# A change to a kernel

A Trainium2 kernel in Tile. Each change is traced through the code before it is run; then its result is given, and at the end why.

## The inputs

From the reference program:

~~~python
D_MODEL = 2048
BATCH = 1
SEQ = 256
DEPTH = 1
GRID_W = 64
WIN_H = 8
WIN_W = 16
Q_BLOCK = 128
HEAD_DIM = 128
NA_WIDTH = D_MODEL // 2
NA_HEADS = NA_WIDTH // HEAD_DIM
SSM_WIDTH = D_MODEL // 4
SSM_CH = 16
SSM_GROUPS = SSM_WIDTH // SSM_CH
SSM_STATE = 64
MEM_WIDTH = D_MODEL // 4
MEM_HEADS = 4
MEM_HEAD_DIM = MEM_WIDTH // MEM_HEADS
N_MEM = 256
MIX_WIDTH = NA_WIDTH + SSM_WIDTH + MEM_WIDTH
IN_WIDTH = 3 * NA_WIDTH + SSM_WIDTH + MEM_WIDTH
D_FF = 4 * D_MODEL
EPS = 1e-6
DT_MIN = 1e-3
DT_MAX = 1e-1
LAM_RE_MAX = -1e-4
kernel_name = "hybrid_natten_s5_memory_block"
_first_inputs = setup_inputs
_narrow_inputs = setup_inputs
~~~

The reference program's inputs, by name, type and shape:

~~~text
x: float32 [1, 256, 2048]
mem: float32 [1, 256, 2048]
norm_mix_pre: float32 [1, 2048]
w_in: float32 [1, 2048, 4096]
na_rpb: float32 [1, 8, 15, 31]
ssm_lam_re: float32 [1, 2, 32, 64]
ssm_lam_im: float32 [1, 2, 32, 64]
ssm_log_dt: float32 [1, 2, 32]
ssm_b_re: float32 [1, 2, 32, 64, 16]
ssm_b_im: float32 [1, 2, 32, 64, 16]
ssm_c_re: float32 [1, 2, 32, 16, 64]
ssm_c_im: float32 [1, 2, 32, 16, 64]
ssm_d: float32 [1, 32, 16]
w_glu: float32 [1, 512, 512]
b_glu: float32 [1, 512]
mem_norm: float32 [1, 2048]
w_mem_kv: float32 [1, 2048, 1024]
out_norm_na: float32 [1, 1024]
out_norm_ssm: float32 [1, 512]
out_norm_mem: float32 [1, 512]
w_out: float32 [1, 2048, 2048]
norm_mix_post: float32 [1, 2048]
norm_mlp_pre: float32 [1, 2048]
w_ff1: float32 [1, 2048, 8192]
w_ff2: float32 [1, 8192, 2048]
norm_mlp_post: float32 [1, 2048]
~~~

## The kernel

This version passes the check below. Parts that the changes do not touch are left out, as marked.

~~~python
import math
from contextlib import ExitStack
import numpy as np
import concourse.bass as bass
import concourse.tile as tile
from concourse import mybir
from concourse._compat import with_exitstack
from concourse.masks import make_identity
F32 = mybir.dt.float32
F32R = mybir.dt.float32r
I32 = mybir.dt.int32
AF = mybir.ActivationFunctionType
ALU = mybir.AluOpType
AX = mybir.AxisListType
PSUM = bass.MemoryType.PSUM
S = 256
D = 2048
KT = D // 128
DFF = 4 * D
GRID_W = 64
WIN_H = 8
WIN_W = 16
NAH = 8
# ... lines 24 to 29 stand in the diff
G1 = 6
HALF = DFF // 2 // 128
LASTK = 12
MARGIN = 200.0
MARGIN1 = 1200.0
NORM_ACT = 0
SH_V = 1e9
SH_G = 500.0
BACK_V, BACK_G, BACK_A = 2600.0, 4000.0, 2200.0
WARM0, WARM1 = 7, 10
GLU_AT = 1
V_PRE, V_MEM, V_NA, V_SSM, V_MO, V_POST, V_MLP, V_BGLU, V_D, NV = 0, 16, 32, 40, 44, 48, 64, 80, 84, 88
def plan():
    p = []
    def k_outer(m, cols, rows=KT):
        for k in range(rows):
            p.extend((m, k, c) for c in cols)
    def out_outer(m, cols, ks):
        for c in cols:
# ... lines 49 to 51 left out
    for cols in (range(4), range(4, 8)):
        for k in range(KT - 2, KT):
            p.extend(("w_mem_kv", k, c) for c in cols)
# ... lines 55 to 76 left out
def stream(mats):
    p = plan()
    out = np.empty((len(p) // CH, 128, CH, 128), np.float32)
    flat = {n: w.reshape(w.shape[0] // 128, 128, w.shape[1] // 128, 128) for n, w in mats.items()}
    for i, (m, k, c) in enumerate(p):
        out[i // CH, :, i % CH, :] = flat[m][k, :, c, :]
    return out.reshape(len(p) // CH, 128, CH * 128)
@with_exitstack
def hybrid_kernel(ctx: ExitStack, tc: tile.TileContext, A: dict, out: bass.AP, dbg=None):
    nc = tc.nc
    ctx.enter_context(tc.manual_schedule())
    mult, add, sub = ALU.mult, ALU.add, ALU.subtract
    clk = dict(V=0.0, G=0.0, A=0.0, E=0.0)
    chain = [None, 0.0]
    def book(e, cost):
        t = max(clk[e], clk["E"])
# ... lines 93 to 97 left out
    class Engine:
        def __init__(self, e, raw):
            self.e, self.raw = e, raw
        def __getattr__(self, name):
            f = getattr(self.raw, name)
            e = self.e
            def call(o, *a, **kw):
# ... lines 105 to 107 left out
                if e == "E":
# ... lines 109 to 117 left out
                elif e == "A":
# ... lines 119 to 127 left out
    V, G, ACT, PE = (Engine(e, r) for e, r in zip("VGAE", (nc.vector, nc.gpsimd, nc.scalar, nc.tensor)))
    const = ctx.enter_context(tc.tile_pool(name="const", bufs=1))
    wpool = ctx.enter_context(tc.tile_pool(name="wpool", bufs=3))
    small = ctx.enter_context(tc.tile_pool(name="small", bufs=4))
    ps = ctx.enter_context(tc.tile_pool(name="ps", bufs=1, space=PSUM))
    def acc():
        return ps.tile([128, 512], F32, name="acc", tag="bank", bufs=6)
    def att():
        return ps.tile([128, 512], F32, name="att", tag="bank", bufs=6)
    def big():
        return ps.tile([128, 1024], F32, name="big", tag="big", bufs=1)
    def tt(eng, o, a, b, op):
        eng.tensor_tensor(o, a, b, op=op)
    def stt(o, a, s, b, op0, op1):
        V.scalar_tensor_tensor(o, a, s, b, op0=op0, op1=op1)
    def ts(o, a, s1, op0, s2=None, op1=None, eng=None):
        if op1 is None:
            (eng or V).tensor_scalar(o, a, s1, None, op0=op0)
        else:
            (eng or V).tensor_scalar(o, a, s1, s2, op0=op0, op1=op1)
    def act(o, i, f=AF.Copy, **kw):
        ACT.activation(o, i, f, **kw)
# ... lines 150 to 156 stand in the diff
    nc.scalar.dma_start(vecs, A["vecs"])
    dummy = small.tile([128, 2], F32, name="dummy", bufs=1)
    act(dummy, BD[:, 0, 0:2], AF.Exp)
    lam = const.tile([128, 3, 32], F32, name="lam")
    nc.scalar.dma_start(lam, A["lam"])
    def keep_warm(p, n):
        for _ in range(n):
            PE.matmul(p[:, 0:128], BD[:, 0, :], BD[:, 1, :], start=True, stop=True, skip_group_check=True)
    keep_warm(acc(), WARM0)
    ident = const.tile([128, 128], F32, name="ident")
    make_identity(nc, ident)
    ones = const.tile([128, 2], F32, name="ones")
# ... lines 169 to 174 stand in the diff
    BACK = dict(V=BACK_V, G=BACK_G, A=BACK_A)
    def spawn(gen, pri=1, uses="VA", after=None):
        i = sum(1 for t in tasks if t[0] <= pri)
        tasks.insert(i, [pri, gen, clk[after] + MARGIN + MARGIN1 if after else clk["E"], uses])
        return gen
    def live(gen):
        return any(t[1] is gen for t in tasks)
    def step(t):
        chain[:] = ["", clk["E"]]
        try:
            more = next(t[1])
            t[2] = clk["E"] if more or not chain[0] else chain[1] + (MARGIN1 if t[0] <= 1 else 0.0)
# ... lines 187 to 191 left out
    def tick():
        for t in list(tasks):
            more = t[2] <= clk["E"]
            while more and all(clk[e] - clk["E"] < BACK[e] for e in t[3]):
                more = step(t)
    def drain(g):
        while live(g):
            me = next(t for t in tasks if t[1] is g)
            was = dict(clk)
            clk["E"] = max(clk["E"], me[2])
            step(me)
            if clk == was:
# ... lines 204 to 206 left out
                if clk == was:
                    clk["E"] += 500.0
    def after(ns):
        t = clk["E"] + ns
        while clk["E"] < t:
            yield
    def wait_for(g):
        while live(g):
            yield
    wsrc = A["w"]
# ... lines 217 to 222 left out
    class W:
        raw = {}
# ... lines 225 to 231 left out
    def w_dma(upto):
        while W.nd <= min(upto, NCHUNK - 1):
            c = W.nd
            for f in before_dma.pop(c, ()):
                f()
            W.raw[c] = wpool.tile([128, CH * 128], F32, name="wraw", tag="wraw", bufs=3)
            for a, b in zip(cuts(c), cuts(c)[1:]):
                nc.sync.dma_start(W.raw[c][:, a:b], wsrc[c][:, a:b])
            W.nd += 1
    def conv_high(c):
# ... lines 242 to 245 left out
        W.con[c] = tuple((hold[0] if keep else wpool).tile([128, CH * 128], F32R, name=n, tag=n, bufs=keep or 3)
                         for n in ("wh", "wl"))
        if c:
            act(W.con[c][0], W.raw[c])
    def conv_low(c):
        h, l = W.con[c]
        r = W.raw.pop(c)
        for a, b in zip(cuts(c), cuts(c)[1:]):
            if c == 0:
                act(h[:, a:b], r[:, a:b])
            tt(V, l[:, a:b], r[:, a:b], h[:, a:b].bitcast(F32), sub)
        W.end[c] = max(clk["A"], clk["V"])
        w_dma(c + PREF)
    def w_conv(upto):
        while W.nv <= min(upto, NCHUNK - 1):
            conv_high(W.nv)
            conv_low(W.nv)
            W.nv += 1
    def take(n):
        if W.pos == CH:
            if W.cur >= 0:
                del W.con[W.cur]
            W.cur += 1
            W.pos = 0
            w_conv(min(W.cur + AHEAD + max(0, min(4, W.cur + 11 - NCHUNK)), W.cap))
            if W.cur > 0:
                tick()
        elif W.pos == CH // 2:
            tick()
        h, l = W.con[W.cur]
        clk["E"] = max(clk["E"], W.end[W.cur])
        a, b = W.pos * 128, (W.pos + n) * 128
        W.pos += n
        return h[:, a:b], l[:, a:b]
    def mm3(o, wh, wl, xh, xl, start, stop):
        PE.matmul(o, wh, xh, start=start, stop=False, skip_group_check=True)
        PE.matmul(o, wh, xl, start=False, stop=False, skip_group_check=True)
        PE.matmul(o, wl, xh, start=False, stop=stop, skip_group_check=True)
    def mm_tok(o, fh, fl, wh, wl, start, stop):
        PE.matmul(o, fh, wh, start=start, stop=False, skip_group_check=True)
        PE.matmul(o, fh, wl, start=False, stop=False, skip_group_check=True)
        PE.matmul(o, fl, wh, start=False, stop=stop, skip_group_check=True)
    def rms(srcs, inv, name, bank=att, bcast=True, root=None, copy=True):
        v = small.tile([128, 2], F32, name="rv", tag="rv")
        if isinstance(srcs, list):
            p = bank()
            for i, s in enumerate(srcs):
                for t in range(2):
                    PE.matmul(p[:, t:t + 1], s[:, t * 128:(t + 1) * 128], ones[:, 0:1], start=(i == 0 and t == 0),
                              stop=(i == len(srcs) - 1), skip_group_check=True)
            ts(v, p[:, 0:2], inv, mult, EPS, add)
        else:
            V.tensor_reduce(v, srcs, axis=AX.X, op=add)
            ts(v, v, inv, mult, EPS, add)
        r = const.tile([128, 2], F32, name="rs_" + name)
# ... lines 301 to 307 left out
        for t in range(2):
            PE.matmul(p[:, 256 + t * 128:256 + (t + 1) * 128], r[:, t:t + 1].to_broadcast([128, 128]), ident,
                      start=True, stop=True, skip_group_check=True)
        if not copy:
            return r, p[:, 256:512]
        b = const.tile([128, 256], F32, name="rb_" + name, tag="rb", bufs=3)
# ... lines 314 to 316 left out
    def run(g):
        while True:
# ... lines 319 to 322 left out
    def rsqrt(r, v):
# ... lines 324 to 326 left out
        ts(h, v.bitcast(I32), 1, ALU.logical_shift_right)
        ts(y.bitcast(I32), h, -1.0, mult, 1597463007.0, add)
        ts(v, v, 0.5, mult)
        for i in range(3):
            tt(V, t, y, y, mult)
            stt(t, t, 1.0 if i < 2 else -1.0, v, mult, mult)
            stt(r if i == 2 else y, t, -1.5 if i < 2 else 1.5, y, add, mult)
    def rsqrt_pool(r, v):
# ... lines 335 to 337 left out
        tt(G, y, v, mhalf[:, 0:n], ALU.pow)
        tt(V, t, y, y, mult)
        stt(t, t, -0.5, v, mult, mult)
        stt(r, t, 1.5, y, add, mult)
# ... lines 342 to 344 left out
    a2 = A2.enter_context(tc.tile_pool(name="a2", bufs=1, side="right"))
# ... lines 346 to 349 left out
    def x_in(k0, k1):
        q = k0 // 8
        if q not in xst:
            xst[q] = a2.tile([128, 8, 256], F32, name="xst", tag="AB", bufs=2)
        nc.sync.dma_start(xst[q][:, k0 - 8 * q:k1 - 8 * q, :], A["xT"][:, k0:k1, :])
    def m_in(q):
        mst[q] = a1.tile([128, 4, 256], F32, name="mst", tag="xst", bufs=2)
        nc.sync.dma_start(mst[q], A["memT"][:, 4 * q:4 * q + 4, :])
    def sumsq(name, src, eng=None, **kw):
        if name not in sums:
            sums[name] = a1.tile([128, 256], F32, name="sum_" + name, tag="sums", bufs=2)
            act(sums[name], src, AF.Square, **kw)
            return
        q = a1.tile([128, 256], F32, name="sq", tag="sq", bufs=2)
        act(q, src, AF.Square, **kw)
        tt(G, sums[name], sums[name], q, add)
    def x_prep(k):
        src = xst[k // 8][:, k % 8, :]
        split(xH[:, k, :], xL[:, k, :], src, col(V_PRE, k))
    tokst, part = {}, {}
    TOK = D // 2
    def tok_in(name, i):
        tokst[name, i] = a1.tile([128, TOK], F32, name="tokst", tag="v", bufs=2)
        t, h = i // 2, i % 2
        nc.sync.dma_start(tokst[name, i], A[name][:, t, h * TOK:(h + 1) * TOK])
# ... lines 375 to 381 left out
    def m_prep(k):
        src = mst[k // 4][:, k % 4, :]
        m = a1.tile([128, 2, 256], F32R, name="memS", tag="asb", bufs=4)
        memS[k] = m
        split(m[:, 0, :], m[:, 1, :], src, col(V_MEM, k))
    def at(table, c, f, *a):
        table.setdefault(c, []).append(lambda: f(*a))
# ... lines 389 to 393 left out
            at(before_dma, c, x_in, k, k + 2)
        at(before_conv, c, x_prep, k)
        at(before_conv, 16 + k, m_prep, k)
    for q in range(4):
        at(before_dma, 10 + 2 * q if q < 2 else 14 + 4 * q, m_in, q)
        at(before_dma, 6 + 2 * q, tok_in, "xt", q)
        at(before_conv, 8 + 2 * q, tok_sum, "xt", q)
        at(before_dma, 16 + 2 * q, tok_in, "mt", q)
        at(before_conv, 18 + 2 * q, tok_sum, "mt", q)
# ... lines 403 to 410 stand in the diff
        lam_ops.append(lambda: ts(o, a, s1, op0, s2, op1, eng=G))
    def gt(o, a, b, op):
        lam_ops.append(lambda: tt(G, o, a, b, op))
    def horner(p, x, cs):
        gs(p, x, cs[0], mult, cs[1], add)
        for c in cs[2:]:
            gt(p, p, x, mult)
            gs(p, p, c, add, 1.0, mult)
    def nearest(k, x, f):
        gs(k, x, f, mult, 12582912.0, add)
        gs(k, k, -12582912.0, add, 1.0, mult)
    def minus(r, x, k, parts, t):
        for i, c in enumerate(parts):
            gs(t, k, -c, mult, 0.0, add)
            gt(r, x if i == 0 else r, t, add)
    def exp32(o, x):
        t, n, r = s32("t"), s32("k"), s32("r")
        ni = small.tile([128, 32], I32, name="eni", tag="eni", bufs=1)
        gs(o, x, 88.0, ALU.min, -87.0, ALU.max)
        nearest(n, o, 1.4426950408889634)
        minus(r, o, n, (0.693359375, -2.12194440054690583e-4), t)
        gs(ni, n, 127.0, add, 8388608.0, mult)
        horner(t, r, [1.0 / math.factorial(i) for i in range(7, 0, -1)] + [1.0])
        gt(o, t, ni.bitcast(F32), mult)
    lam_ops = []
    def lam_list():
        LR, LI, LD = lam[:, 0, :], lam[:, 1, :], lam[:, 2, :]
        dt, mag = s32("dt"), s32("mag")
        exp32(dt, LD)
        gs(lr, LR, LAM_RE_MAX, ALU.min, 3.0e38, ALU.min)
        gt(mag, lr, dt, mult)
        exp32(mag, mag)
        gt(th, LI, dt, mult)
        k, r, y, sn, cs, t = s32("k"), s32("r"), s32("y"), s32("sn"), s32("cs"), s32("t")
        q, c, s = s32("q"), s32("c"), s32("s")
        nearest(k, th, 2 / math.pi)
        minus(r, th, k, (1.5703125, 4.837512969970703125e-4, math.pi / 2 - 1.5703125 - 4.837512969970703125e-4), t)
# ... lines 448 to 451 left out
        gt(sn, t, r, add)
        horner(cs, y, [(-1.0) ** i / math.factorial(2 * i) for i in range(6, 0, -1)] + [1.0])
        nearest(q, k, 0.25)
        gs(t, q, -4.0, mult, 0.0, add)
        gt(k, k, t, add)
        gt(q, k, k, mult)
        gs(y, q, 1.0, ALU.is_equal, 1.0, mult)
        gt(k, k, y, mult)
        gs(y, q, 0.0, ALU.is_equal, 1.0, mult)
        gs(q, q, 4.0, ALU.is_equal, 1.0, mult)
        gt(y, y, q, sub)
        gt(c, cs, y, mult)
        gt(t, sn, k, mult)
        gt(c, c, t, sub)
        gt(s, sn, y, mult)
        gt(t, cs, k, mult)
# ... lines 468 to 474 stand in the diff
        gt(den, den, t, add)
        lam_ops.append(lambda: V.reciprocal(den, den))
        gs(r, lbr, -1.0, add, 1.0, mult)
        gt(a, r, lr, mult)
        gt(b, lbi, LI, mult)
        gt(a, a, b, add)
        gt(cfr, a, den, mult)
        gt(a, lbi, lr, mult)
        gt(b, r, LI, mult)
# ... lines 484 to 655 stand in the diff
        act(t, t, AF.Tanh, scale=math.sqrt(2.0 / math.pi))
        yield
        stt(yg[:, ut, :], t, 1.0, y, add, mult)
        if dbg:
# ... lines 660 to 700 stand in the diff
        yHL["H"] = a2.tile([128, 4, 256], F32R, name="yH", tag="AB", bufs=2)
        yHL["L"] = a2.tile([128, 4, 256], F32R, name="yL", tag="AB", bufs=2)
        half = const.tile([128, 1], F32, name="half")
        V.memset(half, 0.5)
        for ut in range(4):
            split(yHL["H"][:, ut, :], yHL["L"][:, ut, :], yg[:, ut, :], half)
            yield True
    def att_task(qk, vt, bias, hl, name, gcol):
        q, k = qk[:, 0, :], qk[:, 1, :]
        p = att()
        for t in range(2):
            PE.matmul(p[:, t * 256:(t + 1) * 256], q[:, t * 128:(t + 1) * 128], k, start=True, stop=True,
                      skip_group_check=True)
        P = a1.tile([128, 2, 256], F32, name="P", tag="asb", bufs=4)
        Pf = P.rearrange("p a b -> p (a b)")
        if bias is None:
            ts(Pf, p, -SCALE, mult)
        else:
            stt(Pf, p, -SCALE, bias.rearrange("p a b -> p (a b)"), mult, sub)
        mn = small.tile([128, 2], F32, name="mn", tag="mn")
        sm = small.tile([128, 2], F32, name="sm", tag="sm")
        V.tensor_reduce(mn, P, axis=AX.X, op=ALU.min)
        for t in range(2):
            act(P[:, t, :], P[:, t, :], AF.Exp, bias=mn[:, t:t + 1], scale=-1.0, accum_out=sm[:, t:t + 1])
        yield
        V.reciprocal(sm, sm)
        for t in range(2):
            if NORM_ACT:
                act(P[:, t, :], P[:, t, :], AF.Copy, scale=sm[:, t:t + 1])
            else:
                ts(P[:, t, :], P[:, t, :], sm[:, t:t + 1], mult)
        yield
        p = att()
        for kt in range(2):
            for t in range(2):
                PE.transpose(p[:, kt * 256 + t * 128:kt * 256 + (t + 1) * 128], P[:, t, kt * 128:(kt + 1) * 128],
                             ident)
# ... lines 738 to 740 left out
        p = att()
        for kt in range(2):
            PE.matmul(p[:, 0:256], vt[:, kt, :], PT[:, kt, :], start=(kt == 0), stop=(kt == 1),
                      skip_group_check=True)
        if gcol is None:
            act(hl, p[:, 0:256])
        else:
            split(hl[0], hl[1], p[:, 0:256], gcol)
        sumsq(name, p[:, 0:256])
# ... lines 750 to 761 stand in the diff
        st_rx["t"], st_rx["b"] = yield from rms(part["xt"], 1.0 / D, "x")
    pu = big()
    pq = [att(), att()]
    def g0out(o):
        return pu[:, o * 256:(o + 1) * 256] if o < 4 else pq[(o - 4) // 2][:, (o % 2) * 256:(o % 2) * 256 + 256]
    for k in range(KT):
        if k == 13:
            rx = spawn(rx_task(), pri=1)
        for o in range(8):
            wh, wl = take(1)
            mm3(g0out(o), wh, wl, xH[:, k, :], xL[:, k, :], start=(k == 0 and o % 2 == 0), stop=(k == KT - 1))
    qkm = a1.tile([128, MEMH, 2, 256], F32, name="qkm")
    drain(rx)
    def g0_evac():
        b = st_rx["b"]
        tt(V, uT, pu.rearrange("p (a b) -> p a b", a=4), b[:, None, :].to_broadcast([128, 4, 256]), mult)
        for j in range(2):
            tt(V, qkm[:, 2 * j:2 * j + 2, 0, :], pq[j].rearrange("p (a b) -> p a b", a=2),
# ... lines 780 to 789 stand in the diff
            if q == 1:
                yield
        ssm_done.append(1)
        if dbg:
            dbg("uT", uT.rearrange("p a b -> p (a b)"))
        yield
    ge = spawn(g0_evac(), pri=1)
    def rm_task():
        st_rx["mt"], st_rx["mb"] = yield from rms(part["mt"], 1.0 / D, "m")
# ... lines 799 to 806 left out
    def mem_v(k):
        wh, wl = take(4)
        m = memS[k]
        for t in range(2):
            s = slice(t * 128, (t + 1) * 128)
            mm_tok(pv[t], m[:, 0, s], m[:, 1, s], wh, wl, start=(k == 0), stop=(k == KT - 1))
    for k in range(KT):
        if k == 12:
            rm = spawn(rm_task(), pri=1)
# ... lines 816 to 829 left out
    for j in range(2):
        tt(V, qkm[:, 2 * j:2 * j + 2, 1, :], pk[j].rearrange("p (a b) -> p a b", a=2),
           st_rx["mb"][:, None, :].to_broadcast([128, 2, 256]), mult)
    for t in range(2):
        act(vm[:, t, :], pv[t], AF.Copy, scale=st_rx["mt"][:, t:t + 1])
    def mem_task():
        for h in range(MEMH):
            yield from att_task(qkm[:, h], vm[:, :, h * 128:(h + 1) * 128], None, (mixm[:, 0, h, :], mixm[:, 1, h, :]),
                                "mo", col(V_MO, h))
        st_rx["mo"], _ = yield from rms([sums["mo"]], 1.0 / 512, "mo", bcast=False)
    mt = spawn(mem_task(), pri=1, after="V")
    naT = []
    biasT = {}
    def load_bias(h):
        biasT[h] = a1.tile([128, 2, 256], F32, name="bias", tag="xst", bufs=2)
        nc.sync.dma_start(biasT[h], A["bias"][h])
    for g in range(2):
        pv2 = [acc(), acc()]
        for k in range(KT):
            wh, wl = take(4)
            for t in range(2):
                s = slice(t * 128, (t + 1) * 128)
                mm_tok(pv2[t], xH[:, k, s], xL[:, k, s], wh, wl, start=(k == 0), stop=(k == KT - 1))
        vt = a1.tile([128, 2, 512], F32, name="v", tag="v", bufs=2)
        for t in range(2):
            act(vt[:, t, :], pv2[t], AF.Copy, scale=rsX[:, t:t + 1])
        for h in range(4 * g, 4 * g + 4):
# ... lines 857 to 864 left out
            tt(V, qk, pp.rearrange("p (a b) -> p a b", a=2), rbX[:, None, :].to_broadcast([128, 2, 256]), mult)
            hh = h % 4
            naT.append(spawn(att_task(qk, vt[:, :, hh * 128:(hh + 1) * 128], biasT[h], yna[:, h, :], "na", None),
                             pri=1, after="V"))
    drain(mt)
    acc1 = a1.tile([128, 2, D], F32, name="acc1", tag="x16", bufs=2)
    mixn = a1.tile([128, 2, NAH, 256], F32R, name="mixn", tag="x16", bufs=2)
    def na_fin():
        for h in range(NAH):
            yield from wait_for(naT[h])
            split(mixn[:, 0, h, :], mixn[:, 1, h, :], yna[:, h, :], col(V_NA, h))
            yield
    def na_rms():
        yield from wait_for(nf)
        st_rx["na"], _ = yield from rms([sums["na"]], 1.0 / 1024, "na", bcast=False)
    nf = spawn(na_fin(), pri=1)
    nr = spawn(na_rms(), pri=1)
    def out_group(mh, ml, n):
        po = [acc(), acc()]
        for k in range(n):
            wh, wl = take(4)
            for t in range(2):
                s = slice(t * 128, (t + 1) * 128)
                mm_tok(po[t], mh[:, k, s], ml[:, k, s], wh, wl, start=(k == 0), stop=(k == n - 1))
        return po
    def quarter(o):
        return slice(o * 512, (o + 1) * 512)
    for o in range(4):
        po = out_group(mixm[:, 0], mixm[:, 1], 4)
        for t in range(2):
            act(acc1[:, t, quarter(o)], po[t], AF.Copy, scale=st_rx["mo"][:, t:t + 1])
    drain(nf)
    mixs = {}
    def glu():
        yH, yL = yHL["H"], yHL["L"]
# ... lines 900 to 913 left out
                t = a2.tile([128, 256], F32, name="gt", tag="gt", bufs=1)
# ... lines 915 to 923 left out
        return spawn(fin(), pri=0)
    def post1(o, po):
        yield from wait_for(nr)
# ... lines 927 to 977 left out
    pt = []
# ... lines 979 to 981 left out
    W.cap = W.cur + 2
# ... lines 983 to 986 left out
    for t, c, _ in parts:
# ... lines 988 to 1001 left out
    V.tensor_reduce(v1, s1, axis=AX.X, op=add)
# ... lines 1003 to 1032 left out
    def ff1(p, wh, wl, k, start, stop):
        PE.matmul(p[:, 0:512], wh, hs[:, k].rearrange("p a b -> p (a b)"), start=start, stop=False,
                  skip_group_check=True)
# ... lines 1036 to 1047 left out
    W.cap = NCHUNK
# ... lines 1049 to 1072 left out
    C = ExitStack()
# ... lines 1074 to 1078 left out
    def load_g3(o):
        g3t[o] = cp.tile([128, 512], F32, name="g3", tag="g3", bufs=2)
        nc.sync.dma_start(g3t[o], A["g3"][:, o * 512:(o + 1) * 512].to_broadcast([128, 512]))
    fs = small.tile([128, 2, 4], F32, name="fs", bufs=1)
    def f_evac(p, o):
# ... lines 1084 to 1086 left out
        stt(f, r, 0.0, r, ALU.max, mult)
        yield
        act(fH[:, o, :], f)
        tt(V, fL[:, o, :], f, fH[:, o, :].bitcast(F32), sub)
    def g1_evac():
        for o in range(G1):
            yield from f_evac(pg[o], o)
            yield
    s3 = small.tile([128, 2, 4], F32, name="s3", bufs=1)
    def x1_task():
# ... lines 1097 to 1101 left out
        V.tensor_reduce(vb, s3, axis=AX.X, op=add)
        ts(vb, vb, 1.0 / D, mult, EPS, add)
# ... lines 1104 to 1106 left out
    def fin_pre():
        load_g3(3)
        tt(V, r22, rt, rt, mult)
        stt(r24, r22, 1.0 / D, r22, mult, mult)
        V.tensor_reduce(vb, fs[:, :, 0:3], axis=AX.X, op=add)
        tt(V, vb, vb, r24, mult)
        ts(vb, vb, EPS, add)
    def fin(t, p):
        s = slice(t, t + 1)
        f, q = (cp.tile([128, 512], F32, name=n, tag=n, bufs=2) for n in ("fr", "ff"))
        act(q, p, AF.Square, accum_out=fs[:, t, 3:4])
        stt(v[:, s], fs[:, t, 3:4], r24[:, s], vb[:, s], mult, add)
        tt(V, f, p, g3t[3], mult)
        tt(G, y[:, s], v[:, s], mhalf[:, s], ALU.pow)
        tt(V, tn[:, s], y[:, s], y[:, s], mult)
        stt(tn[:, s], tn[:, s], -0.5, v[:, s], mult, mult)
        tt(G, y[:, s], y[:, s], r22[:, s], mult)
        stt(r[:, s], tn[:, s], 1.5, y[:, s], add, mult)
        c = slice(512, 1024)
        act(facc[:, t, c], facc[:, t, c], AF.Copy, scale=r[:, s])
        tt(G, facc[:, t, c], facc[:, t, c], x1[:, t, c], add)
        for o in (0, 2, 3, 1):
            c = slice(o * 512, (o + 1) * 512)
            if o != 1:
                stt(facc[:, t, c], facc[:, t, c] if o < 3 else f, r[:, s], x1[:, t, c], mult, add)
            nc.sync.dma_start(out[t, :, c], facc[:, t, c])
    fe = []
    ge = spawn(g1_evac(), 2)
    for half in range(2):
        o0 = G1 if half == 0 else 0
        for o in range(o0, HALF):
            if half == 0 and o == o0 + 10:
# ... lines 1139 to 1145 left out
            fe.append(spawn(f_evac(pp, o), 1))
        drain(fe[-1])
        if half == 0:
            xt = spawn(x1_task(), 3, "VA")
        else:
            drain(xt)
            B.close()
            E = ExitStack()
            hold.append(E.enter_context(tc.tile_pool(name="hp", bufs=1, side="right")))
        for o in range(4):
            if o < 3:
                po = [acc(), acc()]
            else:
                if half == 0:
                    plast = [big()[:, 0:512], acc()]
# ... lines 1161 to 1165 left out
            for k in range(HALF):
                wh, wl = take(4)
                for t in range(2):
# ... lines 1169 to 1171 left out
                    s = slice(t * 128, (t + 1) * 128)
                    mm_tok(po[t], fH[:, k, s], fL[:, k, s], wh, wl, start=(s0 and k == 0), stop=(s1 and k == HALF - 1))
            c = slice(o * 512, (o + 1) * 512)
# ... lines 1175 to 1181 left out
            if o < 3:
                for t in range(2):
                    if half == 0:
                        act(facc[:, t, c], po[t])
                    else:
                        tt(V, facc[:, t, c], po[t], facc[:, t, c], add)
                        q = cp.tile([128, 512], F32, name="ff", tag="ff", bufs=2)
                        act(q, facc[:, t, c], AF.Square, accum_out=fs[:, t, o:o + 1])
                        tt(G, facc[:, t, c], facc[:, t, c], g3t[o][:, :], mult)
        if half == 0:
            fH = cp.tile([128, HALF, 256], F32R, name="fH", tag="fH")
            fL = cp.tile([128, HALF, 256], F32R, name="fL", tag="fL")
# ... lines 1194 to 1200 stand in the diff
    def fmajor(a):
        return np.ascontiguousarray(a.T.reshape(KT, 128, a.shape[0]).transpose(1, 0, 2))
    def cols(v):
        return v.reshape(-1, 128).T
    A = {}
    A["w"] = stream({n: f(n) for n in ("w_in", "w_mem_kv", "w_glu", "w_out", "w_ff1", "w_ff2")})
    A["xT"] = fmajor(I["x"][0][PERM])
    A["memT"] = fmajor(I["mem"][0])
    A["vecs"] = np.ascontiguousarray(np.concatenate(
        [cols(f(n)) for n in ("norm_mix_pre", "mem_norm", "out_norm_na", "out_norm_ssm", "out_norm_mem",
                              "norm_mix_post", "norm_mlp_pre", "b_glu")] + [cols(f("ssm_d").reshape(-1))], axis=1))
    A["xt"] = np.ascontiguousarray(I["x"][0][PERM].reshape(2, 128, D).transpose(1, 0, 2))
    A["mt"] = np.ascontiguousarray(I["mem"][0].reshape(2, 128, D).transpose(1, 0, 2))
    A["post"] = np.ascontiguousarray(f("norm_mix_post").reshape(1, D))
    A["g3"] = np.ascontiguousarray(f("norm_mlp_post").reshape(1, D))
    def per_state(v):
        return v.reshape(2, 4, 4, 2, 64).transpose(3, 4, 1, 0, 2).reshape(128, 32)
# ... lines 1218 to 1235 stand in the diff
    r, c = t // GRID_W, t % GRID_W
    r0, c0 = np.clip(r - kh // 2, 0, rows - kh), np.clip(c - kw // 2, 0, GRID_W - kw)
    inside = ((r[None] >= r0[:, None]) & (r[None] < r0[:, None] + kh)
              & (c[None] >= c0[:, None]) & (c[None] < c0[:, None] + kw))
    dr = np.clip(r[None] - r[:, None] + WIN_H - 1, 0, 2 * WIN_H - 2)
    dc = np.clip(c[None] - c[:, None] + WIN_W - 1, 0, 2 * WIN_W - 2)
    b = np.where(inside[None], f("na_rpb")[:, dr, dc], np.float32(MASKED))
    b = b[:, PERM][:, :, PERM].reshape(NAH, 2, 128, S).transpose(0, 2, 1, 3)
    A["bias"] = np.ascontiguousarray(b.astype(np.float32, copy=False))
    return A
def kernel(**inputs):
    import concourse.bacc as bacc
    from concourse.bass_utils import run_bass_kernel_spmd
    arrays = {f"in_{k}_dram": v for k, v in arrange(inputs).items()}
    nc = bacc.Bacc("TRN2", target_bir_lowering=False, num_devices=1)
    A = {k[3:-5]: nc.dram_tensor(k, v.shape, mybir.dt.from_np(v.dtype), kind="ExternalInput").ap()
         for k, v in arrays.items()}
    out = nc.dram_tensor("out_0_dram", (2, 128, D), F32, kind="ExternalOutput").ap()
    with tile.TileContext(nc) as tc:
# ... lines 1255 to 1258 stand in the diff
~~~

## The check

Each version is built for the chip and then run in the instruction-level simulator with its race detector on. The run must end, and the outputs must be finite and agree with the reference within bounds. A version can fail by a data race, a semaphore race, a deadlock, NaN or inf, wrong values, a read of memory that it has not written, or a refusal by the build. The simulator fills memory that was never written with NaN and refuses most reads of bytes that still belong to an earlier tile. Tile gives a tile its slot at its first write; tiles of one tag take their slots in the order in which the code first writes them, while other ready work may be reordered; a deadlock over slots is found when the kernel is built. The race detector takes semaphore waits and drains, with what follows from them, as order. Queue order serves between TensorE's matmuls and transposes, except in the row-tile case below; on another engine it does not order a compute instruction's write after an earlier compute instruction's read, whatever the distance. It also counts as data races, when nothing orders them, two engines on one PSUM bank and 32-partition quadrant, reads included; two matmuls from different row tiles of one tiling mode into one bank and quadrant; and two Pool instructions in which different Q7 cores both read or both write the same 16 partitions, the cores being counted from each operand's start partition. A wait on an engine's compute instruction covers its earlier compute instructions. Most reads of SBUF or PSUM bytes last written under another tensor's name are refused, padding included.

## Change 1, to the kernel above

~~~diff
--- before.py
+++ after.py
@@ -24,6 +24,8 @@
 MEMH = 4
 EPS = 1e-6
 LAM_RE_MAX = -1e-4
+NB = S // 4
+LEV = 6
 SCALE = 128 ** -0.5
 MASKED = -3.0e38
 CH = 8
@@ -150,7 +152,7 @@
     def split(h, l, src, g):
         act(h, src, AF.Copy, scale=g)
         stt(l, src, g, h.bitcast(F32), mult, sub)
-    BD2 = const.tile([128, 2, 2, 128], F32, name="BD2")
+    BD2 = const.tile([128, 2, 7, 128], F32, name="BD2")
     V.memset(BD2.rearrange("p a b c -> p (a b c)"), 0.0)
     BD = BD2[:, 0]
     vecs = const.tile([128, NV], F32, name="vecs")
@@ -169,6 +171,8 @@
     G.memset(ones, 1.0)
     mhalf = const.tile([128, 2], F32, name="mhalf")
     G.memset(mhalf, -0.5)
+    pmask = const.tile([128, 2], F32, name="pmask")
+    V.tensor_reduce(pmask, ident.rearrange("p (a j c) -> p j a c", a=4, j=2), axis=AX.XY, op=add)
     def col(base, i=0):
         return vecs[:, base + i:base + i + 1]
     tasks = []
@@ -403,8 +407,8 @@
     n32 = [0]
     def t32(name):
         return const.tile([128, 32], F32, name=name)
-    lr, th, r2, lbr, lbi, cfr, cfi = (t32(n) for n in ("lr", "th", "r2", "lbr", "lbi", "cfr", "cfi"))
-    pw = const.tile([128, 7, 2, 32], F32, name="pw")
+    lr, th, lbr, lbi, cfr, cfi = (t32(n) for n in ("lr", "th", "lbr", "lbi", "cfr", "cfi"))
+    pw = a2.tile([128, LEV, 3, 32], F32, name="pw")
     def s32(name):
         return small.tile([128, 32], F32, name=name, tag=name, bufs=1)
     def gs(o, a, s1, op0, s2, op1):
@@ -468,7 +472,6 @@
         gt(s, s, t, add)
         gt(lbr, mag, c, mult)
         gt(lbi, mag, s, mult)
-        gt(r2, mag, mag, mult)
         den, a, b = k, q, sn
         gt(den, lr, lr, mult)
         gt(t, LI, LI, mult)
@@ -484,172 +487,162 @@
         gt(a, a, b, sub)
         gt(cfi, a, den, mult)
         lam_ops.append(lambda: lam_done.append(1))
-        pc, psn = c, s
-        for l in range(7):
-            a, b = pw[:, l, 0, :], pw[:, l, 1, :]
+        pc, psn = lbr, lbi
+        for l in range(-1, LEV):
+            a, b = (cs, sn) if l < 0 else (pw[:, l, 2, :], pw[:, l, 1, :])
             gt(t, psn, psn, mult)
             gt(a, pc, pc, mult)
             gt(a, a, t, sub)
             gt(b, pc, psn, mult)
             gt(b, b, b, add)
-            if l == 0:
-                gt(k, a, a, mult)
-                gt(t, b, b, mult)
-                gt(k, k, t, add)
-                gs(k, k, -0.5, mult, 1.5, add)
-                gt(a, a, k, mult)
-                gt(b, b, k, mult)
+            if l >= 0:
+                gs(pw[:, l, 0, :], b, -1.0, mult, 0.0, add)
             pc, psn = a, b
+        lam_ops.append(lambda: pw_done.append(1))
     def lam_task():
         lam_list()
         for f in lam_ops:
             f()
             if clk["G"] > clk["E"] + 1600.0:
                 yield
-    def idx(ut, d):
-        return slice(ut * 8 + d * 4, ut * 8 + d * 4 + 4)
-    W1BUFS = 1
-    W1, W1T, CC, TAB, HH = {}, {}, {}, {}, {}
-    TABOK, units = set(), []
-    def bc4(x, d, ut):
-        return x[:, idx(ut, d)][:, :, None].to_broadcast([128, 4, 32])
+    W0, CC, XS = {}, {}, {}
+    def bcd(x, u0, n, k):
+        return x[:, 8 * u0:8 * (u0 + n)][:, None, :, None].to_broadcast([128, 2, 8 * n, k])
+    uT = a2.tile([128, 4, 256], F32, name="uT")
+    U4 = a2.tile([128, 16, NB], F32, name="U4")
+    wx = a2.tile([128, 8, 4, 2, 16], F32, name="wx")
+    V.memset(wx.rearrange("p n l j b -> p (n l j b)"), 0.0)
     def prep_b(ut):
-        w = W1[ut] = a2.tile([128, 2, 2, 4, 64], F32, name="W1", tag="W1", bufs=W1BUFS)
-        nc.sync.dma_start(w, A["b"][:, ut])
+        W0[ut] = a2.tile([128, 2, 2, 4, 2, 16], F32, name="W0", tag="W0", bufs=2)
+        raw = W0[ut].rearrange("p d c q j b -> p (d c q j b)")[:, 0:256]
+        nc.sync.dma_start(raw, A["b"][:, ut])
+        w = a2.tile([128, 2, 2, 4, 4, 16], F32, name="W", tag="W", bufs=1)
         yield from after(6000.0)
+        par = a2.tile([128, 4, 2, 2, 4], F32, name="par", tag="par", bufs=1)
+        for i, x in enumerate((cfr, cfi, lbr, lbi)):
+            act(par[:, i], x[:, 8 * ut:8 * ut + 8].rearrange("p (d q) -> p d q", d=2)[:, :, None, :]
+                .to_broadcast([128, 2, 2, 4]))
+        for l in range(4):
+            o = w[:, :, :, :, l, :]
+            src = (w[:, :, :, :, l - 1, :].rearrange("p d c q b -> p (d c q) b") if l
+                   else raw.rearrange("p (n b) -> p n b", b=16))
+            r_, i_ = (par[:, 2 * min(l, 1) + i].rearrange("p d c q -> p (d c q)")[:, :, None].to_broadcast([128, 16, 16])
+                      for i in range(2))
+            t = a2.tile([128, 2, 2, 4, 16], F32, name="pt", tag="pt", bufs=1)
+            tt(V, t.rearrange("p d c q b -> p (d c q) b"), src, i_, mult)
+            tt(V, o.rearrange("p d c q b -> p (d c q) b"), src, r_, mult)
+            tt(V, o[:, :, 0], o[:, :, 0], t[:, :, 1], sub)
+            tt(V, o[:, :, 1], o[:, :, 1], t[:, :, 0], add)
+            yield True
+        yield
+        act(W0[ut].rearrange("p d c q j b -> p (d c q) j b"),
+            w[:, :, :, :, 0, :].rearrange("p d c q b -> p (d c q) b")[:, :, None, :].to_broadcast([128, 16, 2, 16]))
+        w0_done.add(ut)
+        wt = a2.tile([128, 2, 2, 4, 128], F32, name="W1T", tag="W1T", bufs=1)
         for d in range(2):
-            ob = w[:, d, :, :, 32:64] if d == 0 else w[:, d, :, :, 0:32]
-            ol = w[:, d, :, :, 0:32] if d == 0 else w[:, d, :, :, 32:64]
-            t = a2.tile([128, 2, 4, 32], F32, name="pt", tag="pt", bufs=1)
-            for (o, s, r_, i_) in ((ob, ob, cfr, cfi), (ol, ob, lbr, lbi)):
-                tt(V, t, s, bc4(i_, d, ut)[:, None].to_broadcast([128, 2, 4, 32]), mult)
-                tt(V, o, s, bc4(r_, d, ut)[:, None].to_broadcast([128, 2, 4, 32]), mult)
-                tt(V, o[:, 0], o[:, 0], t[:, 1], sub)
-                tt(V, o[:, 1], o[:, 1], t[:, 0], add)
-                yield True
-        yield
-        wt = W1T[ut] = a2.tile([128, 2, 2, 2, 128], F32, name="W1T", tag="W1T", bufs=2)
+            for j in range(2):
+                h = slice(64 * j, 64 * j + 64)
+                act(wx[h, :, ::-1 if d == 0 else 1, j, :], w[h, d].rearrange("p c q l b -> p (c q) l b"))
+            yield
+            for c in range(2):
+                p = att()
+                for q in range(4):
+                    PE.transpose(p[:, q * 128:(q + 1) * 128], wx[:, 4 * c + q].rearrange("p l j b -> p (l j b)"), ident)
+                act(wt[:, d, c].rearrange("p q m -> p (q m)"), p)
+            yield
+        yield from until(lambda: ssm_done)
+        if ut % 2 == 0:
+            XS[ut // 2] = a2.tile([128, 2, 16, NB], F32, name="XS", tag="AB", bufs=2)
         for d in range(2):
             p = att()
+            X = p.rearrange("p (c q m) -> p c q m", c=2, q=4)
             for c in range(2):
-                for h in range(2):
-                    PE.transpose(p[:, (2 * c + h) * 128:(2 * c + h + 1) * 128],
-                                 w[:, d, c, 2 * h:2 * h + 2, :].rearrange("p a b -> p (a b)"), ident)
-            act(wt[:, d].rearrange("p a b c -> p (a b c)"), p)
+                for q in range(4):
+                    PE.matmul(X[:, c, q, :], wt[:, d, c, q, :], U4[:, 4 * ut + q, :], start=True, stop=True,
+                              skip_group_check=True)
+            c0 = 8 * (ut % 2) + 4 * d
+            o = XS[ut // 2][:, :, c0:c0 + 4, :]
+            act(o[:, :, :, ::-1] if d else o, X)
             yield
+        xs_done.add(ut)
     def prep_c(ut):
-        cc = CC[ut] = a2.tile([128, 2, 2, 2, 4, 32], F32, name="CC", tag="CC", bufs=2)
-        nc.sync.dma_start(cc[:, :, 0], A["c"][:, ut])
+        cc = CC[ut] = a2.tile([128, 4, 2, 8, 32], F32, name="CC", tag="CC", bufs=2)
+        nc.sync.dma_start(cc[:, 0], A["c"][:, ut])
         yield from after(6000.0)
-        for d in range(2):
-            C, L = cc[:, d, 0], cc[:, d, 1]
-            ts(C[:, 1], C[:, 1], -1.0, mult, 0.0, add, eng=G)
-            t = a2.tile([128, 2, 4, 32], F32, name="pt2", tag="pt2", bufs=1)
-            tt(G, t, C, bc4(lbi, d, ut)[:, None].to_broadcast([128, 2, 4, 32]), mult)
-            tt(G, L, C, bc4(lbr, d, ut)[:, None].to_broadcast([128, 2, 4, 32]), mult)
+        act(cc[:, 0, 1], cc[:, 0, 1], AF.Copy, scale=-1.0)
+        for l in range(1, 4):
+            C, L = cc[:, l - 1], cc[:, l]
+            t = a2.tile([128, 2, 8, 32], F32, name="ps", tag="ps", bufs=1)
+            tt(G, t, C, bcd(lbi, ut, 1, 32), mult)
+            tt(G, L, C, bcd(lbr, ut, 1, 32), mult)
             tt(G, L[:, 0], L[:, 0], t[:, 1], add)
             tt(G, L[:, 1], L[:, 1], t[:, 0], sub)
-            yield d == 0
+            yield True
+        yield
     def k0(ut):
         p = att()
-        w, cc = W1[ut], CC[ut]
+        cc = CC[ut]
         for d in range(2):
             for q in range(4):
-                b = (32, 64) if d == 0 else (0, 32)
                 for c in range(2):
-                    PE.matmul(p[32 * q:32 * q + 32, d * 32:d * 32 + 32], w[:, d, c, q, b[0]:b[1]],
-                              cc[:, d, 0, c, q, :], start=(c == 0), stop=(c == 1), skip_group_check=True,
+                    PE.matmul(p[32 * q:32 * q + 32, 96 * d:96 * d + 96],
+                              W0[ut][:, d, c, q].rearrange("p j b -> p (j b)"),
+                              cc[:, 0:3, c, 4 * d + q, :], start=(c == 0), stop=(c == 1), skip_group_check=True,
                               tile_position=(0, 32 * q))
         BD = BD2[:, ut % 2]
         for q in range(4):
             r = slice(32 * q, 32 * q + 32)
-            act(BD[r, :, r], p[r, 0:64].rearrange("p (a b) -> p a b", a=2))
-        stt(BD, ident[:, None, :].to_broadcast([128, 2, 128]), col(V_D, ut), BD, mult, add)
-    def table(ut, d):
-        T = TAB[ut, d] = a2.tile([128, 2, 4, 128], F32, name="tab", tag="tab", bufs=2)
-        t = a2.tile([128, 2, 4, 64], F32, name="tabt", tag="tabt", bufs=1)
-        G.memset(T[:, 0, :, 0:1], 1.0)
-        G.memset(T[:, 1, :, 0:1], 0.0)
-        for l in range(7):
-            k = 1 << l
-            def p(c):
-                return pw[:, l, c, idx(ut, d)][:, None, :, None].to_broadcast([128, 2, 4, k])
-            E, O = T[:, :, :, 0:k], T[:, :, :, k:2 * k]
-            tt(G, t[:, :, :, 0:k], E, p(1), mult)
-            tt(G, O, E, p(0), mult)
-            tt(G, O[:, 0], O[:, 0], t[:, 1, :, 0:k], sub)
-            tt(G, O[:, 1], O[:, 1], t[:, 0, :, 0:k], add)
-            if l >= 3:
-                yield True
-        yield
-        TABOK.add((ut, d))
-    uT = a2.tile([128, 4, 256], F32, name="uT")
-    U2 = a2.tile([128, 8, 128], F32, name="U2")
-    def unit(ut, d):
-        X = big()
-        X5 = X.rearrange("p (h c s m) -> p h c s m", h=2, c=2, s=2)
-        for c in range(2):
-            for q in range(4):
-                h = 64 * (q % 2)
-                PE.matmul(X5[:, q % 2, c, q // 2, :], W1T[ut][h:h + 64, d, c, q // 2, :], U2[h:h + 64, 2 * ut + q // 2, :],
-                          start=True, stop=True, skip_group_check=True)
-        T = TAB[ut, d]
-        AB = a2.tile([128, 2, 2, 512], F32, name="AB", tag="AB", bufs=2)
-        a, b = AB[:, 0], AB[:, 1]
-        a4 = a.rearrange("p c (q m) -> p c q m", q=4)
-        b4 = b.rearrange("p c (q m) -> p c q m", q=4)
-        for c in range(2):
-            Xc = X5[:, :, c].rearrange("p h s m -> p s h m")
-            tt(V, a4[:, c].rearrange("p (s h) m -> p s h m", s=2), Xc,
-               T[:, 0].rearrange("p (s h) m -> p s h m", s=2), mult)
-            tt(V, b4[:, c].rearrange("p (s h) m -> p s h m", s=2), Xc,
-               T[:, 1].rearrange("p (s h) m -> p s h m", s=2), mult)
-        big_free.append(1)
-        yield
-        tt(V, a[:, 0], a[:, 0], b[:, 1], add if d == 0 else sub)
-        tt(V, a[:, 1], a[:, 1], b[:, 0], sub if d == 0 else add)
-        for q in range(4):
-            i = ut * 8 + d * 4 + q
-            for c in range(2):
-                z = a[:, c, q * 128:(q + 1) * 128]
-                if d:
-                    z = z[:, ::-1]
-                V.tensor_tensor_scan(z, r2[:, i:i + 1].to_broadcast([128, 128]), z, 0.0, op0=mult, op1=add)
-            if q in (0, 2):
-                yield True
-        yield
-        n = 2 * ut + d
-        yield from until(lambda: n < 2 or n - 2 in h_free)
-        Hd = HH[ut, d] = a2.tile([128, 2, 4, 128], F32, name="H", tag="H", bufs=2)
-        tt(V, Hd, a4, T[:, 0][:, None].to_broadcast([128, 2, 4, 128]), mult)
-        tt(G, b4, a4, T[:, 1][:, None].to_broadcast([128, 2, 4, 128]), mult)
-        units.append(1)
-        tt(G, Hd[:, 0], Hd[:, 0], b4[:, 1], sub if d == 0 else add)
-        tt(G, Hd[:, 1], Hd[:, 1], b4[:, 0], add if d == 0 else sub)
-        yield
-    yg = a2.tile([128, 4, 256], F32, name="yg")
+            for j in range(2):
+                act(BD[r, 0:6, 32 * q + 16 * j:32 * q + 16 * j + 16],
+                    p[r, 0:192].rearrange("p (a b) -> p a b", a=6)[:, :, 16 * j:16 * j + 16], AF.Copy,
+                    scale=pmask[r, j:j + 1])
+        yield
+        tt(V, BD[:, 6, :], BD[:, 0, :], BD[:, 3, :], add)
+        stt(BD[:, 0:7:3, :], ident[:, None, :].to_broadcast([128, 3, 128]), col(V_D, ut), BD[:, 0:7:3, :], mult, add)
+    def tree(g):
+        X = XS[g]
+        cols = slice(16 * g, 16 * g + 16)
+        for up, l in [(1, l) for l in range(LEV)] + [(0, l) for l in range(LEV - 2, -1, -1)]:
+            h = 1 << l
+            d0 = 2 * h - 1 if up else 3 * h - 1
+            n = len(range(d0, NB, 2 * h))
+            dst, src = X[:, :, :, d0::2 * h], X[:, :, :, d0 - h:NB - h:2 * h]
+            t = a2.tile([128, 2, 16, NB // 2], F32, name="ps", tag="ps", bufs=1)[:, :, :, 0:n]
+            tt(G, t, src[:, ::-1], pw[:, l, 0:2, cols][:, :, :, None].to_broadcast([128, 2, 16, n]), mult)
+            tt(G, dst, dst, t, add)
+            tt(G, t, src, pw[:, l, 2, cols][:, None, :, None].to_broadcast([128, 2, 16, n]), mult)
+            tt(G, dst, dst, t, add)
+            yield True
+        yield
+    yg = uT
     yHL = {}
     def ssm_out(ut):
         p = att()
         BD = BD2[:, ut % 2]
-        for i in range(2):
-            PE.matmul(p[:, i * 128:(i + 1) * 128], BD[:, i, :], uT[:, ut, i * 128:(i + 1) * 128], start=(i == 0),
+        for n, (m, i, k, o) in enumerate(((6, 1, 2, 1), (0, 0, 1, 0), (3, 3, 1, 3), (1, 0, 2, 1), (4, 2, 2, 1),
+                                          (2, 0, 1, 2), (5, 3, 1, 1))):
+            PE.matmul(p[:, o * NB:(o + k) * NB], BD[:, m, :], uT[:, ut, i * NB:(i + k) * NB], start=(n == 0),
                       stop=False, skip_group_check=True)
-        for i in range(2):
+        H = XS[ut // 2]
+        for i in range(4):
             for d in range(2):
-                lam_c = (d == 0) == (i == 0)
+                l = (i + 1) % 4 if d == 0 else (4 - i) % 4
                 for c in range(2):
                     for q in range(4):
-                        o0, h0, n = (0, 0, 128) if not lam_c else (1, 0, 127) if d == 0 else (0, 1, 127)
-                        PE.matmul(p[32 * q:32 * q + 32, i * 128 + o0:i * 128 + o0 + n],
-                                  CC[ut][:, d, 1 if lam_c else 0, c, q, :], HH[ut, d][:, c, q, h0:h0 + n],
-                                  start=False, stop=(d == 1 and c == 1), skip_group_check=True,
+                        h = H[:, c, 8 * (ut % 2) + 4 * d + q, :]
+                        if d == 0:
+                            o0, h = (1, h[:, 0:NB - 1]) if l else (0, h)
+                        else:
+                            o0, h = (0, h[:, NB - 2::-1]) if l else (0, h[:, ::-1])
+                        n = NB - 1 if l else NB
+                        PE.matmul(p[32 * q:32 * q + 32, i * NB + o0:i * NB + o0 + n], CC[ut][:, l, c, 4 * d + q, :],
+                                  h, start=False, stop=(i == 3 and d == 1 and c == 1), skip_group_check=True,
                                   tile_position=(0, 32 * q))
-        y = a2.tile([128, 256], F32, name="gy", tag="gy", bufs=1)
+        y = yg[:, ut, :]
         t = a2.tile([128, 256], F32, name="gt", tag="gt", bufs=1)
         act(y, p[:, 0:256])
         act(t, p[:, 0:256], AF.Square)
-        h_free.update((2 * ut, 2 * ut + 1))
+        out_done.add(ut)
         yield
         ts(t, t, 0.044715, mult, 1.0, add, eng=G)
         tt(G, t, t, y, mult)
@@ -660,41 +653,34 @@
             dbg(f"y{ut}", y)
         yield
     ssm_done = []
-    def tab_task():
-        for n in range(8):
-            while n - len(units) >= 2:
-                yield
-            yield from table(n // 2, n % 2)
-    prepb, prepc, k0s, unit_end, big_free, lam_done = set(), set(), set(), set(), [], []
+    prepc, k0s, trees, out_done, w0_done, xs_done = (set() for _ in range(6))
+    lam_done, pw_done = [], []
     def until(f):
         while not f():
             yield
     def prep_task():
         yield from until(lambda: lam_done)
         for ut in range(4):
-            yield from until(lambda: ut < W1BUFS or ut - W1BUFS in k0s)
+            yield from until(lambda: ut < 2 or ut - 2 in k0s)
             yield from prep_b(ut)
-            prepb.add(ut)
-    def unit_task(par):
-        for n in range(par, 8, 2):
-            ut, d = n // 2, n % 2
-            yield from until(lambda: ssm_done and ut in prepb and (ut, d) in TABOK and len(big_free) == n
-                             and n - len(units) < 2)
-            yield from unit(ut, d)
-            unit_end.add(n)
-    h_free = set()
+    def pool_task():
+        for g in range(2):
+            for ut in (2 * g, 2 * g + 1):
+                yield from until(lambda: ut < 2 or ut - 2 in out_done)
+                yield from prep_c(ut)
+                prepc.add(ut)
+            yield from until(lambda: pw_done and 2 * g in xs_done and 2 * g + 1 in xs_done)
+            yield from tree(g)
+            trees.add(g)
     def k0_task():
-        yield from until(lambda: lam_done)
         for ut in range(4):
-            yield from until(lambda: ut < 2 or 2 * ut - 4 in h_free)
-            yield from prep_c(ut)
-            yield from until(lambda: ut in prepb)
-            k0(ut)
+            yield from until(lambda: ut in prepc and ut in w0_done and (ut < 2 or ut - 2 in out_done))
+            yield from k0(ut)
             k0s.add(ut)
             yield
     def ssm_task():
         for ut in range(4):
-            yield from until(lambda: 2 * ut + 1 in unit_end and ut in k0s)
+            yield from until(lambda: ut // 2 in trees and ut in k0s)
             yield from ssm_out(ut)
         yield from ssm_fin()
     def ssm_fin():
@@ -750,12 +736,10 @@
         yield
     def first():
         yield from lam_task()
-        spawn(tab_task(), 7, "G")
-        spawn(unit_task(0), 4, "VG")
-        spawn(unit_task(1), 4, "VG")
+        spawn(pool_task(), 4, "G")
     spawn(first(), 2, "G")
     spawn(prep_task(), 3, "VA")
-    spawn(k0_task(), 3, "GA")
+    spawn(k0_task(), 3, "VA")
     st = spawn(ssm_task(), 5, "GA")
     st_rx = {}
     def rx_task():
@@ -780,10 +764,10 @@
                b[:, None, :].to_broadcast([128, 2, 256]), mult)
         yield
         for q in range(4):
-            for i in range(2):
-                o = U2[64 * (q % 2) + 32 * i:64 * (q % 2) + 32 * i + 32, q // 2:8:2, :]
-                s = uT[32 * q:32 * q + 32, :, i * 128:(i + 1) * 128]
-                if i:
+            for i in range(4):
+                o = U4[32 * i:32 * i + 32, q:16:4, :]
+                s = uT[32 * q:32 * q + 32, :, i * NB:(i + 1) * NB]
+                if i % 2:
                     act(o, s)
                 else:
                     V.tensor_copy(o, s)
@@ -1194,7 +1178,7 @@
     E.close()
     X1.close()
     C.close()
-PERM = np.concatenate([np.arange(0, S, 2), np.arange(1, S, 2)])
+PERM = np.concatenate([np.arange(i, S, 4) for i in range(4)])
 def arrange(inputs):
     I = {k: np.asarray(v) for k, v in inputs.items()}
     f = lambda n: I[n][0]
@@ -1218,18 +1202,14 @@
     ldt = np.broadcast_to(f("ssm_log_dt")[:, :, None], (2, 32, 64))
     A["lam"] = np.ascontiguousarray(np.stack([per_state(f("ssm_lam_re")), per_state(f("ssm_lam_im")), per_state(ldt)],
                                              axis=1))
-    def blocks(re, im):
-        z = np.zeros((2, 64, 4, 2, 2, 4, 2, 16), np.float32)
-        for c, a in enumerate((re, im)):
-            a = a.reshape(2, 4, 4, 2, 64, 16).transpose(3, 4, 1, 0, 2, 5)
-            for j in range(2):
-                z[j, :, :, :, c, :, j, :] = a[j]
-        return z.reshape(128, 4, 2, 2, 4, 32)
-    b = blocks(f("ssm_b_re"), f("ssm_b_im"))
-    A["b"] = np.zeros((128, 4, 2, 2, 4, 64), np.float32)
-    A["b"][:, :, 0, :, :, 32:] = b[:, :, 0]
-    A["b"][:, :, 1, :, :, :32] = b[:, :, 1]
-    A["c"] = blocks(f("ssm_c_re").transpose(0, 1, 3, 2), f("ssm_c_im").transpose(0, 1, 3, 2))
+    def blocks(re, im, axis):
+        return np.stack([a.reshape(2, 4, 4, 2, 64, 16).transpose(3, 4, 1, 0, 2, 5).reshape(128, 4, 2, 4, 16)
+                         for a in (re, im)], axis=axis)
+    A["b"] = np.ascontiguousarray(blocks(f("ssm_b_re"), f("ssm_b_im"), 3).reshape(128, 4, 256))
+    c = blocks(f("ssm_c_re").transpose(0, 1, 3, 2), f("ssm_c_im").transpose(0, 1, 3, 2), 2).reshape(128, 4, 2, 8, 16)
+    A["c"] = np.zeros((128, 4, 2, 8, 32), np.float32)
+    for j in range(2):
+        A["c"][64 * j:64 * j + 64, ..., 16 * j:16 * j + 16] = c[64 * j:64 * j + 64]
     rows = S // GRID_W
     kh, kw = min(WIN_H, rows), WIN_W
     t = np.arange(S)
@@ -1255,4 +1235,4 @@
         hybrid_kernel(tc, A, out)
     r = run_bass_kernel_spmd(nc, [arrays], core_ids=[0])
     y = np.asarray(r.results[0]["out_0_dram"])
-    return np.ascontiguousarray(y.transpose(1, 0, 2)).reshape(1, S, D)
+    return np.ascontiguousarray(y.reshape(4, NB, D).transpose(1, 0, 2)).reshape(1, S, D)
~~~

### Trace

1. The hunks in order.
- Constants: `NB = 64` and `LEV = 6`.
- `BD2` grows to `[128, 2, 7, 128]`; new `pmask` `[128, 2]`.
- `r2` goes; `pw` moves to pool `a2` as `[128, 6, 3, 32]`.
- Lambda powers are recomputed; `pw_done` is new.
- `W1`, `TAB`, `AB` and `H` go. `W0`, `W`, `par`, `wx`, a larger `W1T`, `XS` (tag `AB`), `U4`, a larger `CC` and `ps` come. `yg` becomes `uT`.
- `k0` becomes a generator with 96-column matmuls; `unit` and `table` give way to `tree`; `ssm_out` handles four phases.
- Tasks: `pool_task` replaces `tab_task` and `unit_task`, with new sets as guards.
- `U4` copies, `PERM` by 4, host layouts of `b` and `c`, and the output un-permutation.

2. `pmask`. `ident.rearrange("p (a j c) -> p j a c", a=4, j=2)` has c = 16, and the sum over a and c leaves 1 where (p // 16) % 2 == j. `make_identity` writes `ident` earlier under its own name. `keep_warm` reads `BD[:, 0]` and `BD[:, 1]` after the whole-tile memset. Both close.

3. Lambda powers. `pc, psn = lbr, lbi`; the pass l = -1 squares into `(cs, sn)`, giving lambda^2; l = 0 gives lambda^4 in `pw[:, 0, 2]` and `pw[:, 0, 1]`, with the negated imaginary part in slot 0; l = 5 gives lambda^128. Are `cs` and `sn` still needed? `b` was `sn`, last read in `gt(a, a, b, sub)` before `cfi`; `cs` was last read for `s`. `lbr` and `lbi` are only read here. `pw_done` is appended last. The lost normalisation only means that true powers are held, as the tree needs.

4. Host layouts. `blocks` gives `[p, ut, d, q, b]`; stacking at axis 3 yields `(d c q b)` = 256, matching `raw`. For c, axis 2 gives `[128, 4, 2, 8, 16]`, padded to 32 columns with half j at 16j. `cc[:, 0]` is `[128, 2, 8, 32]`. `per_state` orders columns as 8·ut + 4·d + q, which `bcd` and `cols` use.

5. `prep_b`. `raw` is the first 256 floats of `W0`'s 512, written by the DMA. l = 0 multiplies by `cfr, cfi` (`par` 0, 1), l = 1..3 by `lbr, lbi` (`par` 2, 3). The strides of `w` are q 64, c 256, d 512, so `(d c q)` merges. `o[:, :, 0]` minus `t[:, :, 1]` and `o[:, :, 1]` plus `t[:, :, 0]` is the complex product. `W0` is then overwritten from `w` level 0, after `raw` was read.
Does `wx` have unwritten bytes? The memset covers all 1024 floats; each half writes only its own j, so the off blocks stay zero. For d = 0 the level is reversed, so phase i carries lambda^(3-i); for d = 1 it carries lambda^i.

6. Chunk inputs. The transposed rows are (l j b), that is 32·i + channel. `U4[32 * i:32 * i + 32, q:16:4, :]` comes from `uT[32q:32q+32, :, i*NB:...]`, so index 4·ut + q and the partition both match. The matmul writes 8 × 64 = 512 fp32, one bank; each `start=True` clears bits only, and no region accumulates afterwards. `U4` is complete before `ssm_done.append(1)`, and the `until(lambda: ssm_done)` precedes the matmuls.

7. `tree`. Up, h = 1: dst 1, 3..63 (32), src `0:63:2` (32). h = 32: dst 63, src 31, n = 1. Down, h = 16: dst 47, src `31:48:32` gives 31. h = 1: dst 2..62 (31), src `1:63:2` (31). This is a Brent–Kung scan with (lambda^4)^h. `src[:, ::-1]` times slots 0, 1 gives (-im·x1, im·x0), and slot 2 adds the real part. Pool operands have three free dims and span all partitions, so each core keeps its own 16; no PSUM operand occurs.

8. `k0`. `W0` holds the same 16 columns for both j, so column block j of the product is right only on rows of parity j; `scale=pmask[r, j:j+1]` keeps exactly those. Block index is 3d + l, six blocks over 192 columns, all written. `start=(c == 0)` reopens the bank on quadrant q only after the earlier (d, q) pair is complete. K is 128 throughout, so there is one row tile. The moving operand `cc[:, 0:3, c, 4 * d + q, :]` is `[128, 3, 32]` against a 96-column output: equal counts, but the shape check of the builder is not printed.
`BD[6]` = Kf0 + Kb0, then D is added at 0, 3 and 6.

9. `ssm_out`. The forward end state covers phase 3 fully: l = (i+1)%4 is 1, 2, 3, 0. Backward l = (4-i)%4 is 0, 3, 2, 1. Needed local taps: out 0 Kf0 + D; out 1 both K0 + D, Kf1·u0, Kb1·u2, Kb2·u3; out 2 both K0 + D, Kf1·u1, Kb1·u3, Kf2·u0; out 3 Kb0 + D. The seven tuples give exactly those. The first has `start=True` over columns 64–191 on all quadrants; the Trainium skill's PSUM page says that clears the whole bank, so columns 0–63 and 192–255 are first overwritten, then accumulated.
Shifts: forward output 1..63 reads `h[:, 0:63]`; backward output m reads reversed index 62-m, `h[:, 62::-1]`, 63 elements.

10. `yg = uT`. Does `act(y, p[:, 0:256])` destroy live input? Unit ut's seven matmuls that read `uT[:, ut]` are written before it, `U4` was copied before `ssm_done`, and other units have other slices. No later SSM read of the raw input remains.

11. Slots. `W0` (2) waits on `ut - 2 in k0s`; `CC` (2) on `ut - 2 in out_done`, set after the last matmul reading it; `BD2[ut % 2]` on the same. `W`, `W1T`, `pt` and `par` are serial in one generator; `ps` is serial in `pool_task`. `AB` takes xst 0, 1, then XS 0, 1, then yH, yL; XS starts after `ssm_done`, yH after all `ssm_out`. In `prep_b`, `k0` and `ssm_out` PSUM tiles are evacuated before any yield.

12. A wait cycle? prep_c(0,1), W0(0,1), k0(0,1), tree(0), ssm_out(0,1), prep_c(2,3) run forward. prep_b(2,3) needs only k0s 0, 1. tree(1) needs xs 2, 3. No loop appears. The removed `h_free`, `units` and `big_free` have no remaining printed reader.

13. Space. Old `a2` tags listed: about 70 KiB. New: W0 4, W 4, par 0.25, pt 1, wx 4, W1T 8, AB 16, CC 16, ps 4, uT 4, U4 4, gt 1, pw 2.25, about 68.5 KiB. `const` gains 5 KiB for `BD2` and loses about 1.9. Net growth is under 2 KiB with `a2` open and about 3 KiB afterwards. The totals depend on left-out lines, so a refusal cannot be excluded.

14. Order. `PERM` puts time 4m + i at row 64i + m; `y.reshape(4, NB, D).transpose(1, 0, 2)` restores it, and the bias uses the same `PERM`.

15. Weighing. No fault follows from the printed lines. The riskiest new access is the reuse of `uT` for output, closed by the preceding matmuls and the `U4` copy before `ssm_done`. What remains is a build refusal over space or the three-dimensional moving operand. The forecast is a pass.

Verdict before the run: it passes the check (chance of passing: 77 in 100).

### Result

The version passed the check. It also gave the right result on a Trainium2 chip.

## Why change 1 passed

A near version read memory that it had not written, or went out of bounds:

~~~text
RuntimeError: Attempt to read data for sbuf tensor W0_768 (id: 112) accessed memory that's uninitialized
~~~

From that version to this one:

~~~diff
--- before.py
+++ after.py
@@ -538,4 +538,5 @@
         act(W0[ut].rearrange("p d c q j b -> p (d c q) j b"),
             w[:, :, :, :, 0, :].rearrange("p d c q b -> p (d c q) b")[:, :, None, :].to_broadcast([128, 16, 2, 16]))
+        w0_done.add(ut)
         wt = a2.tile([128, 2, 2, 4, 128], F32, name="W1T", tag="W1T", bufs=1)
         for d in range(2):
@@ -653,5 +654,6 @@
         yield
     ssm_done = []
-    prepb, prepc, k0s, trees, out_done, xs_done, lam_done, pw_done = set(), set(), set(), set(), set(), set(), [], []
+    prepc, k0s, trees, out_done, w0_done, xs_done = (set() for _ in range(6))
+    lam_done, pw_done = [], []
     def until(f):
         while not f():
@@ -673,5 +675,5 @@
     def k0_task():
         for ut in range(4):
-            yield from until(lambda: ut in prepc and ut in W0 and (ut < 2 or ut - 2 in out_done))
+            yield from until(lambda: ut in prepc and ut in w0_done and (ut < 2 or ut - 2 in out_done))
             yield from k0(ut)
             k0s.add(ut)
~~~

The easiest place to break was `W0[ut]`. `prep_b` enters it in the dictionary at once, but the DMA fills only `raw`, the first 256 of 512 floats. The rest, and the final layout, come from the later `act(W0[ut].rearrange(...), ...)`, after the 6000 ns pause and the four level yields. `k0` reads `W0[ut][:, d, c, q]` at offset 256d + 128c + 32q, so every d = 1 slice lies in floats 256 to 511.

The near version let `k0_task` start on `ut in W0`. That is true as soon as the tile is allocated, so `k0` could be issued while `prep_b` was paused. Its run stopped with "sbuf tensor W0_768 ... accessed memory that's uninitialized". The message does not name the reader; likely it is a `k0` matmul on a d = 1 slice.

Here `w0_done.add(ut)` stands directly after that `act`, and the guard is `ut in w0_done`, so the matmul is issued after the write, and Tile's dependency tracking then orders the pair. The deciding rule, that for most reads every byte must be written before it is read, lies behind the message; the guard comes from the code. The passing run and the correct chip result agree.

The trace in hindsight. The forecast was right. Steps 5 and 12 came nearest: step 5 saw that `raw` is 256 of 512 floats and that `W0` is overwritten later, and step 12 put W0 before `k0`. Neither quoted `w0_done`, and step 15 named `uT` reuse as the riskiest access.

Step 12 is false in "prep_b(2,3) needs only k0s 0, 1": `prep_task` also waits for `lam_done` and finishes earlier units first, and `prep_b` itself waits for `ssm_done`. No cycle follows.

The counts in steps 7, 9 and 13 recompute as stated. The result settles two open doubts: the `[128, 3, 32]` moving operand in step 8 and the space in step 13, whose total rested on left-out lines.

To carry over. When generator tasks hand a tile over through a dictionary, check that the consumer's guard is set after the last write of every byte it reads, not when the tile is allocated or only partly loaded.
